# A change to a kernel

A Trainium2 kernel in raw Bass. Each change is traced through the code before it is run; then its result is given, and at the end why.

## The inputs

From the reference program:

~~~python
D_MODEL = 2048
BATCH = 1
SEQ = 256
DEPTH = 1
DEC_BATCH = 8
DEC_SEQ = 4
PAST_LEN = 1024
PAGE_SIZE = 128
MLSTM_HEADS = 8
MLSTM_DH = 128
MLSTM_W = MLSTM_HEADS * MLSTM_DH
MLSTM_CHUNK = 64
MOBA_HEADS = 8
MOBA_DH = 128
MOBA_W = MOBA_HEADS * MOBA_DH
MOBA_BLOCK = 256
MOBA_TOPK = 3
MOBA_QCHUNK = 32
N_MEM = 256
XATTN_HEADS = 4
XATTN_DH = 128
XATTN_W = XATTN_HEADS * XATTN_DH
D_FF = -(-8 * D_MODEL // (3 * 256)) * 256
NORM_EPS = 1e-6
IN_SPLITS = (MLSTM_W, MLSTM_W, MLSTM_W, MLSTM_W, 2 * MLSTM_HEADS, MOBA_W, MOBA_W, MOBA_W, D_MODEL, D_MODEL)
IN_WIDTH = sum(IN_SPLITS)
IN_OFFSETS = tuple(sum(IN_SPLITS[:i + 1]) for i in range(len(IN_SPLITS) - 1))
kernel_name = 'hybrid_mlstm_moba_xattn_decode_step'
~~~

The reference program's inputs, by name, type and shape:

~~~text
x_prompt: float32 [1, 256, 2048]
x_sample: float32 [8, 4, 2048]
cache_k: float32 [1, 80, 128, 8, 128]
cache_v: float32 [1, 80, 128, 8, 128]
cache_mem_k: float32 [1, 8, 256, 4, 128]
cache_mem_v: float32 [1, 8, 256, 4, 128]
state_C: float32 [1, 8, 8, 128, 128]
state_n: float32 [1, 8, 8, 128]
state_m: float32 [1, 8, 8]
page_table: int32 [8, 8]
mem_prompt: float32 [1, 256, 2048]
norm_mix: float32 [1, 2048]
w_in: float32 [1, 2048, 11280]
b_if: float32 [1, 16]
mh_gain: float32 [1, 1024]
w_proj_m: float32 [1, 1024, 2048]
w_proj_a: float32 [1, 1024, 2048]
w_out: float32 [1, 2048, 2048]
norm_xattn: float32 [1, 2048]
norm_mem: float32 [1, 2048]
w_xq: float32 [1, 2048, 512]
w_xk: float32 [1, 2048, 512]
w_xv: float32 [1, 2048, 512]
w_xo: float32 [1, 512, 2048]
norm_ffn: float32 [1, 2048]
w_ffn_gate: float32 [1, 2048, 5632]
w_ffn_up: float32 [1, 2048, 5632]
w_ffn_down: float32 [1, 5632, 2048]
norm_final: float32 [2048]
~~~

## The kernel

This version passes the check below. Parts that the changes do not touch are left out, as marked.

~~~python
import numpy as np
import concourse.bass as bass
from concourse import mybir
from contextlib import ExitStack
F32 = mybir.dt.float32
F32R = mybir.dt.float32r
I32 = mybir.dt.int32
ACT = mybir.ActivationFunctionType
ALU = mybir.AluOpType
AX = mybir.AxisListType.X
ds = bass.ds
P = 128
D = 2048
KT = D // P
TP, NB, TS = 256, 8, 4
NS = NB * TS
NT = TP + NS
# ... lines 18 to 25 left out
OWN = NS - TS
# ... lines 27 to 38 left out
CONST = dict(ident=128, cadd=384, cdist=384, sadd=32, tri=128, tris=32, lastp=128, lasts=32,
             bmask=8, lastm=8, slopes=8, rank=4, sel=32)
CW = sum(CONST.values())
def constants():
    at = np.arange(P)
    c = {}
    c["ident"] = np.eye(P)
    late = at[:, None] - at[None, :]
    tri = np.where(late >= 0, 0.0, NEG)
    c["cadd"] = np.concatenate([tri, np.zeros((P, P)), tri], 1)
    c["cdist"] = np.concatenate([np.where(late >= 0, -late, NEG), -(late + P), np.where(late >= 0, -late, NEG)], 1)
    s = np.arange(NS)
    same = s[:, None] // TS == s[None, :] // TS
    c["sadd"] = np.where(same & (s[:, None] >= s[None, :]), 0.0, NEG)
    c["tri"] = (at[:, None] <= at[None, :]) * 1.0
    c["tris"] = (same & (s[:, None] <= s[None, :])) * 1.0
# ... lines 55 to 61 stand in the diff
    c["rank"] = np.repeat(np.arange(1.0, BLOCKS + 1)[None], P, 0)
    blob = np.zeros((P, CW), np.float32)
    o = 0
    for name, w in CONST.items():
        blob[:c[name].shape[0], o:o + w] = c[name]
        o += w
    row = np.arange(P)
    m, z, i, t = row // 32, row // 16 % 2, row // 4 % 4, row % 4
    up = slope[4 * z + m]
    dec = np.full((P, DEC), NEG, np.float32)
    col = np.arange(SCOLS)
    dec[:, :SCOLS] = -up[:, None] * (PAST + t[:, None] - (128 * (col // 32) + col % 32)[None] + -32 * i[:, None])
    own = np.arange(TS)[None]
    dec[:, SCOLS + OWN:SCOLS + NS] = np.where((own <= t[:, None]) & (i[:, None] == 0), -up[:, None] * (t[:, None] - own), NEG)
# ... lines 76 to 79 left out
class Phase:
    def __init__(self, plan, iters, units, convs, tiles, slots=range(10 ** 3)):
# ... lines 82 to 92 left out
        assert iters == 1 or (convs % 2 == 0 and tiles % 2 == 0)
# ... lines 94 to 114 left out
def hold(eng, sem, value):
    if not (isinstance(value, int) and value <= 0):
        eng.wait_ge(sem, value)
        eng.nop(nofuse=True)
class Chain:
# ... lines 120 to 125 left out
    def end(self, n):
        assert self.k == self.per, (self.k, self.per)
# ... lines 128 to 132 left out
    def sync(self):
        self.eng.wait_ge(self.sem, self.i * self.per + (self.base + self.k))
def build(nc, a, o):
# ... lines 136 to 158 left out
    with ctx:
        arena_at = (nc.sbuf_base + 31) // 32 * 32
        top = [arena_at]
        def at(name, shape, offset, dt=F32):
            return nc.alloc_sbuf_tensor_at(name, shape, dt, offset=offset)
        def put(name, shape, dt=F32):
            off = top[0]
            n = 4 * int(np.prod(shape[1:]))
            top[0] = off + (n + 31) // 32 * 32
            assert top[0] <= nc.sbuf_usable_end, (name, top[0])
            return at(name, shape, off, dt)
# ... lines 170 to 174 left out
        xT_at = top[0]
        xT = put("xT", [P, KT, NT])
        xn_at = top[0]
        xh, xl = put("xn_hi", [P, KT, NT], F32R), put("xn_lo", [P, KT, NT], F32R)
        xn_end = top[0]
        blob_at = top[0]
# ... lines 181 to 184 left out
        K = {}
        off = 0
        for name, w in CONST.items():
            K[name] = blob[:, off:off + w]
            off += w
        ident = K["ident"]
        free0 = top[0]
        hmh, hml = put("hm_hi", [P, H, NT], F32R), put("hm_lo", [P, H, NT], F32R)
        ha0 = top[0]
        hah, hal = put("ha_hi", [P, H, NT], F32R), put("ha_lo", [P, H, NT], F32R)
        s0 = top[0]
        xuh, xul = at("x_first_hi", [P, KT, NT], free0, F32R), at("x_first_lo", [P, KT, NT], xT_at, F32R)
        xs = at("x_with_gain", [P, KT, NT], xn_at + 4 * KT * NT)
        top[0] = ha0
        htmp = put("m_htmp", [P, 2, NT])
        gT = at("m_gT", [16, NT], ha0)
        arow = at("m_arow", [H, 2, NT], ha0)
        gtok = put("m_gtok", [P, 3, 16])
        lf, btok, atok, m0tok, mt = [put(f"m_{n}", [P, 3, H]) for n in ("lf", "b", "a", "m0", "mt")]
        aT = put("m_aT", [H, NT])
        m0bc = put("m_m0bc", [P, NB * H])
        n0T, nnew = put("m_n0T", [P, 64]), put("m_nnew", [P, 64])
        nP = put("m_nP", [P, H])
        noutS, noutP = put("m_noutS", [64, P]), put("m_noutP", [H, P])
# ... lines 209 to 215 stand in the diff
        kw = put("m_kw", [P, 2, 2, P])
        gm, g, ng, wprev, emm, wend, den, rden, rd2, ss, sc = [put(f"m_s{n}", [P, 3, 2]) for n in range(11)]
        decay = put("m_decay", [P, 2, NB])
        gl8, qn8, wsel = put("m_gl8", [32, 2, NB]), put("m_qn8", [32, 2, NB]), put("m_wsel", [32, 2, NB])
        qn = put("m_qn", [32, 2])
        mqpad = at("m_qpad", [P, 2, NB * (NS + TS)], xT_at + 32 * NT)
# ... lines 222 to 227 stand in the diff
        aq, ak, av = [at(f"a_{n}T", [P, 2, NT], xT_at + 4 * 2 * NT * i) for i, n in enumerate("qkv")]
        top[0] += 3 * 4 * 2 * NT
        moba_p = top[0]
        pX, pXT = put("a_P", [P, 2, 384]), put("a_PT", [P, 2, 384])
        kst, vst = put("a_kst", [P, 3, 2, P]), put("a_vst", [P, 3, 2, P])
        arm, asum = put("a_max", [P, 2, 2]), put("a_sum", [P, 2, 2])
        atmp = put("a_tmp", [P, 2, TP])
        moba_end = top[0]
        top[0] = s0 + 4 * (2 * H * NS + H * P)
        qown = put("d_q_own", [P, 2 * (H * NS // 2 + NS // 2)])
        dtab = put("d_table", [P, SCOLS + OWN + NS])
        gather, pick = K["tri"], K["lastp"]
        top[0] = (top[0] + 31) // 32 * 32
        assert top[0] <= moba_p
        top[0] = moba_p
# ... lines 243 to 251 left out
        assert top[0] <= s0 + 4 * KT * NT
        top[0] = s0 + 4 * KT * NT
        pm_w = put("w_pm_raw", [P, H * 256])
        raw.append(pm_w)
        assert top[0] <= moba_end
        top[0] = moba_end
        W = put("d_q_blocks", [P, 2 * (H * 2 * NS + NS // 2)])
        ptab = put("d_pages", [1, NB * PAGES], I32)
        gates = at("x_all_gates", [P, KT, NT], free0)
        U = at("x_um", [P, KT, NT], xT_at)
        sg = at("x_gates", [P, 2, NT], blob_at + 4 * CONST["ident"])
        assert 2 * NT <= CONST["cadd"] + CONST["cdist"]
        top[0] = s0
        U2 = put("x_u", [P, KT, NT])
        ut = at("x_tmp", [P, NT], moba_end)
        top[0] = s0
        memT = put("c_memT", [P, KT, MEM])
        behind = top[0]
        top[0] = behind + 4 * XH * NT
# ... lines 271 to 273 left out
        top[0] = free0
        mxh, mxl = put("c_mem_hi", [P, KT, MEM], F32R), put("c_mem_lo", [P, KT, MEM], F32R)
        mms, mr, mu = [put(f"c_mem_{n}", [P, MEM]) for n in ("ms", "r", "u")]
        assert top[0] <= s0
        top[0] = s0
        mkT, mvT = put("c_mkT", [P, XH, MEM]), put("c_mvT", [P, XH, MEM])
        mKt, mVt = put("c_mKtok", [P, 2, XH * DH]), put("c_mVtok", [P, 2, XH * DH])
        assert top[0] <= behind
        top[0] = xn_at
# ... lines 283 to 285 left out
        ctxh, ctxl = [at(f"c_ctx_{n}", [P, XH, NT], free0 + i * 4 * XH * NT, F32R) for i, n in enumerate(("hi", "lo"))]
        xmx, xsm = put("c_max", [P, XH, 2]), put("c_sum", [P, XH, 2])
        smx, ssm = put("c_smax", [P, 2]), put("c_ssum", [P, 2])
        assert top[0] <= xn_end
        top[0] = behind
        xq = put("c_qT", [P, XH, NT])
        xDP, xPTs = put("c_Ps", [P, 2, MEM]), put("c_PTs", [P, 4, P])
        xqpad = put("c_qpad", [P, NB, XH * (NS + TS)])
        top[0] = free0
# ... lines 295 to 298 left out
        assert top[0] <= nc.sbuf_usable_end
        top[0] = xn_at
# ... lines 301 to 303 left out
        assert top[0] <= xn_end
        B = [ctx.enter_context(nc.psum_tensor(f"bank{b}", [P, 512], F32)) for b in range(8)]
        G = B[0:2]
# ... lines 307 to 309 left out
        def sems(prefix, names):
            return [sem(prefix + n) for n in names.split()]
        const_in, ones_set, params_in, outs = sems("", "const_in ones_set params_in small_outputs_stored")
        landed = [sem(f"raw_landed{s}") for s in range(RING)]
        slot_read = [sem(f"slot_read{s}") for s in range(RING)]
        hi_ready, gemm_done = sems("", "hi_ready gemm_done")
        evac_done = [sem(f"evac_done{b}") for b in range(2)]
        x_in = [sem(f"x_chunk_in{c}") for c in range(4)]
        x0_hi, x0_sq, x0_lo, x0_r, x0_fhi, x0_flo, x0_g, x0_v, gains_in = sems(
            "x0_", "first_hi squares first_lo scaled hi lo gates_scaled v_scaled gains_in")
        sq_ready, sq_used, ms_ready, ln_ready, r_ready, nh_ready, xn_ready = sems(
            "norm_", "squares_summed sum_spread ms_ready ln_ready r_ready hi_ready xn_ready")
        c_exp, c_xm = sems("c_", "exponents_of_head xo_tile_done")
        dch, ach, pch = sems("", "dve_order act_order pool_order")
        g_step = sem("gate_step_done")
        g_t, g_tok, g_abs, g_lf, g_cum, g_a, g_aT, g_aTs = range(1, 9)
        (m_mem, m_zero, m_arow, m_s1, m_g, m_em, m_w, m_ktr, m_kc, m_gl, m_gls, m_we, m_sw, m_s2, m_swt, m_kw,
         m_vx, m_s3, m_hs, m_sq, m_ms, m_sc, m_hsr, m_s4, m_tmp, m_hi, m_lo, m_cadd, m_cp, m_cdec, m_c0in, m_c0s,
         m_cps, m_vtr, m_vc, m_n, m_nt, m_no) = sems("m_", "buffers_set m0_zeroed arow scores g_ready em_ready "
            "w_ready k_transposed k_copied glast_psum glast_exponents wend_ready sw_ready sw_transposed swt_copied "
# ... lines 330 to 335 stand in the diff
        (d_tab, d_pg, d_q, d_step, d_l, d_rl, d_ptr, d_ptc, d_pv, d_va, d_ht, d_h,
         d_hi, d_lo) = sems("d_", "table_in pages_in q_ready step_of_batch_done "
            "p_summed rsum_ready p_transposed pt_copied pv h_rows h_transposed h_ready h_hi h_lo")
        mem_in = sem("c_memory_in")
        x_u, x_uhi, x_ulo, x_back = sems("x_", "u_ready u_hi u_lo loaded_again")
        kv_landed = [sem(f"pages_landed{r}") for r in range(4)]
        kv_read = [sem(f"pages_read{q}") for q in range(2)]
        pm_landed, pm_read = sems("pm_", "landed read")
        landed.append(pm_landed)
        slot_read.append(pm_read)
        (c_kvt, c_kvc, c_out, c_step, c_pv, c_sc, c_st, c_rows, c_sstep, c_spv, c_ctx, c_chi, c_clo, c_xo) = sems("c_",
# ... lines 347 to 350 left out
        f_a, f_hi, f_lo, f_g, f_e, f_sqs, f_squ = sems("f_", "a_ready hi lo gate_scaled gate_exponents squares squares_added")
        y_gain, y_x, y_t, y_ev, y_sq, y_step, y_dve, y_act, y_out = sems("y_",
# ... lines 353 to 361 left out
        def like(half, src):
            k, c = src.shape[1:]
# ... lines 364 to 376 left out
        def _(sp):
# ... lines 378 to 380 left out
            def load(ph, i, u, dst, src):
                s = ph.slot(u)
                hold(sp, slot_read[s], ph.reads(i, u))
                sp.dma_start(dst, src).then_inc(landed[s], 16)
# ... lines 385 to 407 left out
            sp.dma_start(ptab[:], a["page_table"].rearrange("b n -> (b n)").unsqueeze(0)).then_inc(d_pg, 16)
# ... lines 409 to 510 left out
        def _(gp):
# ... lines 512 to 516 left out
            nc.gpsimd.memset(mV[:], 1.0).then_inc(m_mem, 1)
# ... lines 518 to 550 left out
            gp.dma_start(o["m_sample"].rearrange("l b h -> (l b) h"), mt[TS - 1:NS:TS, 2, :]).then_inc(outs, 16)
# ... lines 552 to 624 left out
        def _(act):
            ac = Chain(act, ach)
            def hi(ph, i, u, c, src):
                act.wait_ge(landed[ph.slot(u)], ph.landed(i, u))
                wait(act, gemm_done, ph.conv(i, c - 1))
                nc.scalar.activation(like(wh[ph.half(c)], src), src, ACT.Copy).then_inc(hi_ready, 1)
# ... lines 631 to 643 left out
            def gates_out():
                act.wait_ge(gemm_done, 1)
                nc.scalar.activation(gT[:], G[0][0:16, 0:NT], ACT.Copy).then_inc(evac_done[0], 1)
# ... lines 647 to 651 left out
            def x_hi(c):
                act.wait_ge(x0_r, c + 1)
                nc.scalar.activation(xh[:, 4 * c:4 * c + 4, :], xs[:, 4 * c:4 * c + 4, :], ACT.Copy).then_inc(x0_fhi, 1)
# ... lines 655 to 669 left out
            def mo_evac(i, t):
                u, hh = t // 2, t % 2
                act.wait_ge(gemm_done, p_mo.conv(i, t + 1))
                src = G[p_mo.bank(t)]
                nc.scalar.activation((av, aq, ak)[u][:, hh, :], src[:, 0:NT], ACT.Copy,
                                     scale=SCALE if u == 1 else 1.0).then_inc(evac_done[p_mo.bank(t)], 1)
            def ml_evac(i, t):
                u, hh = t // 2, t % 2
                act.wait_ge(gemm_done, p_ml.conv(i, t + 1))
                src = G[p_ml.bank(t)][:, 0:NT]
                if u == 3:
                    ins = nc.scalar.activation(mo[:, hh, :], src, ACT.Exp, scale=-1.0)
                else:
                    ins = nc.scalar.activation((mv, mq, mk)[u][:, hh, :], src, ACT.Copy, scale=SCALE if u == 2 else 1.0)
                ins.then_inc(evac_done[p_ml.bank(t)], 1)
            def ml_attn(p, j):
# ... lines 686 to 694 left out
                if j == 1:
                    act.wait_ge(m_gls, p + 1)
                    nc.scalar.activation(wend[:], wend[:], ACT.Exp).then_inc(m_we, 1)
                    nc.scalar.activation(decay[:], decay[:], ACT.Exp).then_inc(m_we, 1)
                    act.wait_ge(m_ktr, p + 1)
                    for hh in range(2):
                        src = tok3(B[7 - hh])
                        nc.scalar.activation(mK[:, 0:2, hh, :], src[:, 0:2, :], ACT.Copy)
                        nc.scalar.activation(mK[0:32, 2, hh, :], src[0:32, 2, :], ACT.Copy).then_inc(m_kc, 1)
                if j == 2:
                    act.wait_ge(m_s2, p + 1)
                    for hh in range(2):
# ... lines 707 to 712 stand in the diff
                    ac.run(nc.scalar.activation(ss[:], ss[:], ACT.Ln))
                    ac.sync()
                    nc.scalar.activation(ss[:], ss[:], ACT.Exp, scale=-0.5).then_inc(m_sc, 1)
                if j == 5:
                    act.wait_ge(m_tmp, 2 * p + 2)
                    nc.scalar.activation(hmh[:, ds(2 * p, 2), :], htmp[:], ACT.Copy).then_inc(m_hi, 1)
            def ml_body(i, gemm, attn):
                for j in range(8):
                    if gemm:
# ... lines 722 to 727 left out
                    if not gemm and j < 6:
# ... lines 729 to 733 left out
                            ml_evac(i - 1, 6 + j)
                        ml_attn(i - 1, j)
                    if gemm and j == 5:
                        act.wait_ge(m_vtr, i + 1)
# ... lines 738 to 743 stand in the diff
            with act.Fori(1, 4) as i:
                ac.loop(i - 1, 1)
                ml_body(i, True, True)
            ac.loop(3, 1)
            ml_body(4, False, True)
            ac.end(4)
            def tok_copy(transposed, n, banks, dst, copied):
                act.wait_ge(transposed, n)
                for hh in range(2):
                    src = tok3(banks[hh])
                    nc.scalar.activation(dst[:, 0:2, hh, :], src[:, 0:2, :], ACT.Copy)
                    last = nc.scalar.activation(dst[0:32, 2, hh, :], src[0:32, 2, :], ACT.Copy)
                last.then_inc(copied, 1)
            def mo_attn(p, j):
# ... lines 758 to 769 left out
                if j == 3:
                    act.wait_ge(a_ptr, p + 1)
                    for hh in range(2):
                        last = nc.scalar.activation(pXT[:, hh, :], B[4 + hh][:, 0:384], ACT.Copy)
                    last.then_inc(a_ptc, 1)
                if j == 4:
                    act.wait_ge(a_tmp, p + 1)
                    nc.scalar.activation(hah[:, ds(2 * p, 2), 0:TP], atmp[:], ACT.Copy).then_inc(a_hi, 1)
# ... lines 778 to 781 left out
            def mo_body(i, gemm, attn):
                for j in range(6):
                    if gemm and attn:
# ... lines 785 to 787 left out
                    if not gemm and j == 2:
# ... lines 789 to 796 left out
            def a_copy(dst, src):
                return nc.scalar.activation(dst, src, ACT.Copy)
            def gate_evac(ph, i, t, dst=None):
                act.wait_ge(gemm_done, ph.conv(i, t + 1))
                nc.scalar.activation(sg[:, t:t + 1, :] if dst is None else dst, G[ph.bank(t)][:, 0:NT].unsqueeze(1), ACT.Exp, scale=-1.0).then_inc(evac_done[ph.bank(t)], 1)
            def pm_hi(b, j):
                act.wait_ge(pm_landed, b * 16 + 16)
                wait(act, gemm_done, p_gm.conv(b, 1 + j))
                nc.scalar.activation(like(wh[p_gm.half(2 + j)], pm_src(j)), pm_src(j), ACT.Copy).then_inc(hi_ready, 1)
# ... lines 806 to 818 left out
            def rows_out(b):
                act.wait_ge(d_pv, b + 1)
                act.wait_ge(d_rl, b + 1)
                nc.scalar.activation(hrow[:], B[4][:, 0:2 * P], ACT.Copy, scale=drl[:]).then_inc(d_va, 1)
# ... lines 823 to 846 left out
            def second_half(b, last):
# ... lines 848 to 857 left out
                if last:
                    pa_hi(0, 0)
                    act.wait_ge(d_h, NB)
                    a_copy(hah[:, :, TP:NT], hsd[:]).then_inc(d_hi, 1)
# ... lines 862 to 884 left out
            def g_hi(dst, src, gain, k):
                nc.scalar.activation(dst[:, k, :], src[:, k, :], ACT.Copy, scale=gains[:, gain + k:gain + k + 1]).then_inc(nh_ready, 1)
# ... lines 887 to 1025 left out
            for q in range(2):
                cols = slice(q * (D // 2), (q + 1) * (D // 2))
                nc.scalar.activation(yout[:, 1, cols], yout[:, 1, cols], ACT.Copy, scale=yr[:, 1:2]).then_inc(y_act, 1)
        @block.vector
        def _(dve):
            dc = Chain(dve, dch)
            def lo(ph, i, u, c, src):
                dve.wait_ge(hi_ready, ph.conv(i, c + 1))
                nc.vector.tensor_tensor(like(wl[ph.half(c)], src), src, like(wh[ph.half(c)], src).bitcast(F32),
                                        ALU.subtract).then_inc(slot_read[ph.slot(u)], 1)
# ... lines 1036 to 1058 left out
            def x_scale(c):
                at_ = slice(4 * c, 4 * c + 4)
                nc.vector.tensor_tensor(xs[:, at_, :], xs[:, at_, :], xrb[:].unsqueeze(1).broadcast_to([P, 4, NT]), ALU.mult).then_inc(x0_r, 1)
            def x_lo(c):
# ... lines 1063 to 1065 left out
                nc.vector.tensor_tensor(xl[:, at_, :], xs[:, at_, :], xh[:, at_, :].bitcast(F32), ALU.subtract).then_inc(x0_flo, 1)
            def first_step(j):
# ... lines 1068 to 1088 left out
                if j == 3:
                    by_r(mv, (0, 1)).then_inc(x0_v, 1)
# ... lines 1091 to 1096 left out
                if j == 4:
# ... lines 1098 to 1102 left out
                    nc.vector.scalar_tensor_tensor(lf[:], gtok[:, :, H:2 * H], 0.0, lf[:], ALU.min, ALU.subtract).then_inc(g_step, 1)
# ... lines 1104 to 1109 left out
                if j == 6:
# ... lines 1111 to 1115 left out
                    nc.vector.tensor_tensor(atok[:], gtok[:, :, 0:H], btok[:], ALU.subtract).then_inc(g_step, 1)
# ... lines 1117 to 1125 left out
            def ml_arow(p):
                dve.wait_ge(m_mem, 2)
                for hh in range(2):
                    dve.wait_ge(evac_done[p_ml.bank(2 + hh)], p_ml.evacs(p, 2 + hh) + 1)
                nc.vector.tensor_copy(mqpad[:].rearrange("p h (b c) -> p h b c", c=NS + TS)[:, :, :, 0:TS],
                                      mq[:, :, TP:NT].rearrange("p h (b c) -> p h b c", c=TS))
# ... lines 1132 to 1139 stand in the diff
                    half = C0[:, hh, 4 * q:4 * q + 4, :].rearrange("p b v -> p (b v)")
                    last = nc.vector.tensor_tensor(half, half, B[4 + q][:, :], ALU.add)
                last.then_inc(m_cadd, 1)
            def ml_attn(p, j):
                pair = ds(2 * p, 2)
                if j == 0:
                    dve.wait_ge(m_s1, p + 1)
                    dc.run(nc.vector.tensor_copy(qc[:], B[6][:, 0:2 * P]))
                    dc.run(nc.vector.tensor_tensor(qn8[:], B[6][0:32, 256:272].rearrange("p (h b) -> p h b", b=NB),
                                                   K["bmask"][0:32].unsqueeze(1).broadcast_to([32, 2, NB]), ALU.mult))
                    for hh in range(2):
                        A = B[4 + hh]
                        dc.run(nc.vector.tensor_tensor_reduce(out=X[:, hh, 0:P], in0=A[:, 0:P], in1=K["cadd"][:, 0:P], scale=1.0,
                                                              scalar=NEG, op0=ALU.add, op1=ALU.max, accum_out=gm[:, 0, hh:hh + 1]))
                        dc.run(nc.vector.tensor_tensor_reduce(out=X[:, hh, P:384], in0=A[:, 0:TP], in1=K["cadd"][:, P:384], scale=1.0,
                                                              scalar=NEG, op0=ALU.add, op1=ALU.max, accum_out=gm[:, 1, hh:hh + 1]))
                        dc.run(nc.vector.tensor_tensor_reduce(out=X[0:32, hh, 384:416], in0=A[0:32, TP:NT], in1=K["sadd"][0:32], scale=1.0,
# ... lines 1157 to 1161 left out
                    dc.run(nc.vector.tensor_tensor(wprev[:], m0tok[:, :, pair], g[:], ALU.subtract))
                    dc.run(nc.vector.tensor_tensor(mt[:, :, pair], btok[:, :, pair], g[:], ALU.add))
                    dc.run(nc.vector.tensor_tensor(gl8[:], g[0:32, 2, :].unsqueeze(2).broadcast_to([32, 2, NB]),
                                                   K["lastm"][0:32].unsqueeze(1).broadcast_to([32, 2, NB]), ALU.mult))
# ... lines 1166 to 1168 left out
                if j == 1:
                    dve.wait_ge(m_gl, p + 1)
                    dc.run(nc.vector.tensor_tensor(wend[:, 0:2, :], atok[:, 0:2, pair], B[4][:, 0:2].unsqueeze(1).broadcast_to([P, 2, 2]), ALU.subtract))
                    dc.run(nc.vector.tensor_tensor(wend[0:32, 2, :], atok[0:32, 2, pair], B[4][0:32, 2:4], ALU.subtract))
                    nc.vector.tensor_tensor(decay[:], m0v[:, pair, :], B[4][:, 4:20].rearrange("p (h b) -> p h b", b=NB), ALU.subtract).then_inc(m_gls, 1)
# ... lines 1174 to 1177 left out
                if j == 2:
                    dve.wait_ge(m_we, 2 * p + 2)
                    dve.wait_ge(m_kc, 2 * p + 2)
                    for hh in range(2):
                        dc.run(nc.vector.tensor_scalar(wsel[:, hh, :], K["bmask"][0:32], wend[0:32, 2, hh:hh + 1], None, ALU.mult))
                    for hh in range(2):
# ... lines 1184 to 1190 stand in the diff
                    for hh in range(2):
                        dc.run(nc.vector.tensor_scalar(tq[:, hh, :], B[6][0:32, hh * P:(hh + 1) * P], wprev[0:32, 2, hh:hh + 1], None, ALU.mult))
                    dve.wait_ge(evac_done[p_ml.bank(7)], p_ml.evacs(p, 7) + 1)
                    dve.wait_ge(evac_done[p_ml.bank(6)], p_ml.evacs(p, 6) + 1)
                    dc.run(nc.vector.tensor_scalar(mo[:], mo[:], 1.0, None, ALU.add))
                    dc.sync()
# ... lines 1197 to 1202 stand in the diff
                        N = B[2 + hh]
                        dc.run(nc.vector.tensor_copy(hs[:, 0:2, hh, :], N[:, 0:2 * (P + 1)].rearrange("p (r c) -> p r c", c=P + 1)))
                        dc.run(nc.vector.tensor_tensor(hs[0:32, 2, hh, 0:P], tq[:, hh, :], N[0:32, 258:386], ALU.add))
                        last = nc.vector.tensor_tensor(hs[0:32, 2, hh, P:P + 1], qn[:, hh:hh + 1], N[0:32, 386:387], ALU.add)
# ... lines 1207 to 1233 left out
                    nc.vector.tensor_tensor(hs[:, :, :, 0:P], hs[:, :, :, 0:P], sc[:].unsqueeze(3).broadcast_to([P, 3, 2, P]), ALU.mult).then_inc(m_hsr, 1)
# ... lines 1235 to 1240 left out
                if j == 6:
                    dve.wait_ge(m_hi, p + 1)
                    nc.vector.tensor_tensor(hml[:, pair, :], htmp[:], hmh[:, pair, :].bitcast(F32), ALU.subtract).then_inc(m_lo, 1)
                if j == 7:
                    dve.wait_ge(m_lo, p + 1)
                    dve.wait_ge(m_cps, 16 * p + 16)
            def ml_body(i, gemm, attn):
# ... lines 1248 to 1253 stand in the diff
                        first_step(j)
                    if not gemm and j < 6:
                        lo(p_mo, 0, j // 2, j, src256(p_mo.slot(j // 2), j % 2))
                    if attn:
# ... lines 1258 to 1268 left out
            def mo_attn(p, j):
                pair = ds(2 * p, 2)
                if j == 2:
                    dve.wait_ge(a_s1, p + 1)
                    for hh in range(2):
                        dc.run(nc.vector.scalar_tensor_tensor(pX[:, hh, :], K["cdist"], K["slopes"][:, ds(2 * p + hh, 1)], B[2 + hh][:, 0:384],
# ... lines 1275 to 1281 left out
                    nc.vector.tensor_copy(qs[:, pair, :], aq[:, :, TP:NT])
                    nc.vector.tensor_copy(ks[:, pair, :], ak[:, :, TP:NT]).then_inc(a_qs, 1)
# ... lines 1284 to 1290 left out
                if j == 4:
# ... lines 1292 to 1294 left out
                    nc.vector.tensor_tensor(hal[:, pair, 0:TP], atmp[:], hah[:, pair, 0:TP].bitcast(F32), ALU.subtract).then_inc(a_lo, 1)
            def mo_body(i, gemm):
                for j in range(6):
                    if gemm:
# ... lines 1299 to 1330 left out
            def pm_lo(b, j):
                dve.wait_ge(hi_ready, p_gm.conv(b, 3 + j))
                nc.vector.tensor_tensor(like(wl[p_gm.half(2 + j)], pm_src(j)), pm_src(j),
                                        like(wh[p_gm.half(2 + j)], pm_src(j)).bitcast(F32), ALU.subtract).then_inc(pm_read, 1)
# ... lines 1335 to 1373 left out
            def rows_in(b):
                dve.wait_ge(d_ht, b + 1)
                heads = B[5][:, 0:264].rearrange("p (z c) -> p z c", c=132)[:, :, 0:P].rearrange("p z (m c) -> p z m c", c=32)[:, :, :, 0:TS]
                nc.vector.tensor_copy(hsd[:, :, ds(b * TS, TS)].rearrange("p (z m) t -> p z m t", z=2), heads).then_inc(d_h, 1)
# ... lines 1378 to 1403 left out
            def second_half(b, last):
# ... lines 1405 to 1412 left out
                if last:
# ... lines 1414 to 1416 left out
                    nc.vector.tensor_tensor(hal[:, :, TP:NT], hsd[:], hah[:, :, TP:NT].bitcast(F32), ALU.subtract).then_inc(d_lo, 1)
# ... lines 1418 to 1468 left out
            def u_lo(q):
                dve.wait_ge(x_uhi, q + 1)
                nc.vector.tensor_tensor(xl[:, 4 * q:4 * q + 4, :], U2[:, 4 * q:4 * q + 4, :], xh[:, 4 * q:4 * q + 4, :].bitcast(F32),
                                        ALU.subtract).then_inc(x_ulo, 1)
# ... lines 1473 to 1479 left out
            def add_to_x(ph, i, t, conv, m):
                dve.wait_ge(gemm_done, ph.conv(i, conv + 1))
                nc.vector.tensor_tensor(xT[:, m, :], xT[:, m, :], G[ph.bank(t)][:, 0:NT].unsqueeze(1), ALU.add).then_inc(evac_done[ph.bank(t)], 1)
# ... lines 1483 to 1562 left out
            nc.vector.tensor_copy(xqpad[:].rearrange("p b (h c) -> p b h c", c=NS + TS)[:, :, :, 0:TS],
                                  xq[:, :, TP:NT].rearrange("p h (b t) -> p b h t", t=TS)).then_inc(d_q, 1)
# ... lines 1565 to 1591 left out
            nc.vector.tensor_tensor(xDP[:], xDP[:], ssm[:].unsqueeze(2).broadcast_to([P, 2, MEM]), ALU.mult).then_inc(c_sstep, 1)
# ... lines 1593 to 1605 left out
            for q in range(2):
                dve.wait_ge(c_pv, q + 1)
                nc.vector.tensor_copy(octx[:, 2 * q:2 * q + 2, 0:TP], B[6 + q][:].rearrange("p (h c) -> p h c", c=TP)).then_inc(c_ctx, 1)
                dve.wait_ge(c_chi, q + 1)
                nc.vector.tensor_tensor(ctxl[:, 2 * q:2 * q + 2, :], octx[:, 2 * q:2 * q + 2, :],
                                        ctxh[:, 2 * q:2 * q + 2, :].bitcast(F32), ALU.subtract).then_inc(c_clo, 1)
# ... lines 1612 to 1649 left out
            def up_lo(f, i):
                dve.wait_ge(f_hi, i + (1 + f * (FH // 2)))
                nc.vector.tensor_tensor(fal[:, ds(i * 2, 2), :], fa[:], fah[:, ds(i * 2, 2), :].bitcast(F32), ALU.subtract).then_inc(f_lo, 1)
# ... lines 1653 to 1756 left out
        def _(pe):
            mm = nc.tensor.matmul
            def tile(ph, i, u, c, t, n=NT, x_sem=None, x0=0, x=None):
                tile_hi(ph, i, u, c, t, n, x_sem, x0, x)
                tile_lo(ph, i, u, c, t, n, x)
# ... lines 1762 to 1779 left out
            def one(out, lhsT, rhs, start=True, stop=True):
                return mm(out, lhsT, rhs, start=start, stop=stop)
            def tr(out, src):
                n = src.shape[0]
                return nc.tensor.transpose(out, src, ident[0:n, 0:n])
# ... lines 1785 to 1805 left out
            def first_step(j):
                if j == 2:
                    pe.wait_ge(x0_g, 1)
                    pe.wait_ge(m_mem, 1)
                    tr(B[2][:, 0:16], gT[:, 0:P])
                    tr(B[2][:, 16:32], gT[:, P:TP])
                    tr(B[2][0:32, 32:48], gT[:, TP:NT]).then_inc(g_step, 1)
                if j == 4:
                    pe.wait_ge(g_step, g_lf)
                    one(B[2][:, 48:56], K["tri"], lf[:, 0, :])
                    one(B[2][:, 56:64], ones[:], lf[:, 0, :], stop=False)
                    one(B[2][:, 56:64], K["tri"], lf[:, 1, :], start=False)
                    one(B[2][0:32, 64:72], K["tris"][0:32], lf[0:32, 2, :]).then_inc(g_step, 1)
                if j == 6:
                    pe.wait_ge(g_step, g_a)
                    tr(B[2][0:8, 72:72 + P], atok[:, 0, :])
                    tr(B[2][0:8, 72 + P:72 + TP], atok[:, 1, :])
                    tr(B[2][0:8, 72 + TP:72 + NT], atok[0:32, 2, :]).then_inc(g_step, 1)
                if j == 7:
                    pe.wait_ge(g_step, g_aTs)
            n0v = n0T[:].rearrange("p (b h) -> p h b", h=H)
            def rows(banks, src, n):
                for hh in range(2):
                    tr(banks[hh][:, 0:P], src[:, hh, 0:P])
# ... lines 1830 to 1835 stand in the diff
                    pe.wait_ge(evac_done[p_ml.bank(4)], p_ml.evacs(p, 4) + 1)
# ... lines 1837 to 1842 stand in the diff
                        one(B[2 + hh][0:32, 384:416], mq[:, hh, TP:NT], mk[:, hh, TP:NT])
                        one(B[4 + hh][:, 0:NT], ones[0:H, :], arow[:, hh, :])
                        last = one(B[6][0:32, 256 + 8 * hh:264 + 8 * hh], mq[:, hh, TP:NT], n0v[:, ds(2 * p + hh, 1), :].rearrange("p a b -> p (a b)"))
                    for hh in range(2):
                        for b in range(NB):
                            m = b % GROUPS
                            last = one(B[6][m * NS:(m + 1) * NS, hh * P:(hh + 1) * P], mqpad[:, hh, b * NS:(b + 1) * NS], C0[:, hh, b, :],
                                       start=b < GROUPS, stop=b >= GROUPS)
                    last.then_inc(m_s1, 1)
                if j == 1:
                    pe.wait_ge(m_g, p + 1)
                    rows((B[7], B[6]), mk, 0).then_inc(m_ktr, 1)
                    one(B[4][:, 0:2], K["lastp"], g[:, 1, :])
                    one(B[4][0:32, 2:4], K["lasts"][0:32], g[0:32, 2, :])
                    one(B[4][:, 4:20], ones[0:32, :], gl8[:].rearrange("p h b -> p (h b)")).then_inc(m_gl, 1)
                if j == 2:
                    pe.wait_ge(m_gls, p + 1)
                    pe.wait_ge(m_kc, 2 * p + 2)
                    for hh in range(2):
                        pe.wait_ge(m_sw, 2 * p + hh + 1)
                        for r in range(3):
                            tr(B[4 + hh][:, r * P:(r + 1) * P], X[:, hh, r * P:(r + 1) * P])
                        tr(B[4 + hh][0:32, 384:416], X[0:32, hh, 384:416])
                    one(B[6][0:32, 0:2 * P], K["sel"], qc[:]).then_inc(m_s2, 1)
# ... lines 1867 to 1872 stand in the diff
                        one(N[:, 129:258], swt[:, hh, P:2 * P], mV[:, 0, hh, :], stop=False)
                        one(N[:, 129:258], swt[:, hh, 2 * P:3 * P], mV[:, 1, hh, :], start=False)
                        one(N[0:32, 258:387], swt[0:32, hh, 384:416], mV[0:32, 2, hh, :])
                    for hh in range(2):
                        one(B[7][:, 129 * hh:129 * hh + 129], kw[:, 0, hh, :], mV[:, 0, hh, :], stop=False)
# ... lines 1878 to 1891 stand in the diff
                        tr(B[2 + hh][:, P:TP], hs[:, 1, hh, 0:P])
                        last = tr(B[2 + hh][:, TP:NT], hs[0:32, 2, hh, 0:P])
                    last.then_inc(m_s4, 1)
                if j == 5:
                    pe.wait_ge(m_tmp, 2 * p + 2)
                    pe.wait_ge(m_cadd, 2 * p + 2)
            def ml_body(i, gemm, attn):
                for j in range(8):
                    if attn:
                        ml_attn(i - 1, j)
                    if gemm and attn:
                        tile(p_ml, i, j // 2, j, j)
                    elif gemm and 1 <= j < 6:
                        tile(p_ml, 0, j // 2, j, j, x=(xuh, xul))
                    elif gemm and j >= 6:
                        tile(p_ml, 0, j // 2, j, j, x_sem=x0_flo)
                    if gemm and not attn:
                        first_step(j)
                    if not gemm and j < 6:
                        tile(p_mo, 0, j // 2, j, j)
                    if gemm and j == 4:
# ... lines 1913 to 1919 stand in the diff
            ml_body(4, False, True)
            pe.wait_ge(m_n, 4)
            pe.wait_ge(m_tmp, 8)
            tr(B[2][0:64, 0:P], nnew[:])
            tr(B[2][0:H, P:2 * P], nP[:]).then_inc(m_nt, 1)
            def mo_attn(p, j):
                if j == 1:
                    pe.wait_ge(evac_done[p_mo.bank(0)], p_mo.evacs(p, 0) + 1)
                    pe.wait_ge(evac_done[p_mo.bank(1)], p_mo.evacs(p, 1) + 1)
                    rows((B[4], B[5]), av, 0).then_inc(a_vtr, 1)
                if j == 2:
# ... lines 1931 to 1933 left out
                    for hh in range(2):
                        one(B[2 + hh][:, 0:P], aq[:, hh, 0:P], ak[:, hh, 0:P])
                        last = one(B[2 + hh][:, P:384], aq[:, hh, P:TP], ak[:, hh, 0:TP])
                    last.then_inc(a_s1, 1)
                    rows((B[7], B[6]), ak, 0).then_inc(a_ktr, 1)
                if j == 3:
                    pe.wait_ge(a_vc, p + 1)
                    pe.wait_ge(a_pn, p + 1)
                    for hh in range(2):
                        for r in range(3):
                            last = tr(B[4 + hh][:, r * P:(r + 1) * P], pX[:, hh, r * P:(r + 1) * P])
                    last.then_inc(a_ptr, 1)
                if j == 4:
                    pe.wait_ge(a_kc, p + 1)
                    pe.wait_ge(a_ptc, p + 1)
                    for hh in range(2):
                        c = hh * TP
                        one(B[6][:, c:c + TP], vst[:, 0, hh, :], pXT[:, hh, 0:TP], stop=False)
                        last = one(B[6][:, c + P:c + TP], vst[:, 1, hh, :], pXT[:, hh, TP:384], start=False)
# ... lines 1953 to 1956 left out
            def mo_body(i, gemm, attn):
                for j in range(6):
                    if attn:
                        mo_attn(i - 1, j)
                    if gemm and attn:
                        tile(p_mo, i, j // 2, j, j)
                    if not gemm and j == 2:
                        tile_hi(p_gm, 0, 0, 0, 0)
                    if not gemm and j == 4:
# ... lines 1966 to 2004 left out
            def p_transposes(b):
                hold(pe, d_step, b * D_STEPS + d_p)
                one(B[6][:, 0:1], gather, dsum[:]).then_inc(d_l, 1)
# ... lines 2008 to 2010 left out
                one(B[3][0:NS, PAGES * NS:(PAGES + 1) * NS], DP[:, SCOLS:], pick[:, 0:32]).then_inc(d_ptr, 1)
# ... lines 2012 to 2260 left out
def kernel(**inputs):
# ... lines 2262 to 2268 left out
    rows = [np.asarray(inputs.pop(name)).reshape(-1, P) for name in ("norm_mix", "norm_xattn", "norm_mem", "norm_ffn")]
# ... lines 2270 to 2290 left out
~~~

## The check

Each version is built for the chip and then run in the instruction-level simulator with its race detector on. The run must end, and the outputs must be finite and agree with the reference within bounds. A version can fail by a data race, a semaphore race, a deadlock, NaN or inf, wrong values, a read of memory that it has not written, or a refusal by the build. The simulator fills memory that was never written with NaN and refuses most reads of bytes that still belong to an earlier tile.

## Change 1, to the kernel above

~~~diff
--- before.py
+++ after.py
@@ -55,7 +55,7 @@
     c["lastp"] = np.repeat((at == P - 1)[:, None] * 1.0, P, 1)
     c["lasts"] = (same & (s[:, None] % TS == TS - 1)) * 1.0
     c["sel"] = (at[:, None] % NS == s[None, :]) * 1.0
-    c["bmask"] = (s[:, None] // TS == np.arange(NB)[None, :]) * 1.0
+    c["bmask"] = np.tile((s[:, None] // TS == np.arange(NB)[None, :]) * 1.0, (3, 1))
     c["lastm"] = (s[:, None] == TS * np.arange(NB)[None, :] + TS - 1) * 1.0
     slope = 2.0 ** (-8.0 * np.arange(1, H + 1) / H)
     c["slopes"] = np.repeat(slope[None], P, 0)
@@ -209,7 +209,7 @@
         mq, mk, mv, mo = [put(f"m_{n}T", [P, 2, NT]) for n in "qkvo"]
         mK, mV = put("m_Ktok", [P, 3, 2, P]), put("m_Vtok", [P, 3, 2, P + 1])
         C0 = put("m_C0", [P, 2, NB, P])
-        vexp = put("m_vexp", [32, NB, P])
+        vexp = put("m_vexp", [96, NB, P], F32R)
         xrb, xmsb, xub = [at(f"x_{n}", [P, NT], top[0] + 4 * NT * q) for q, n in enumerate(("r", "ms", "u_"))]
         X, swt = put("m_X", [P, 2, 416]), put("m_SwT", [P, 2, 416])
         hs = put("m_hs", [P, 3, 2, P + 1])
@@ -222,6 +222,9 @@
         qc, tq = at("m_qc", [P, 2 * P], xT_at + 40 * NT), put("m_tq", [32, 2, P])
         cP = put("m_cP", [P, 2, P + 1])
         ntA = put("m_ntA", [P, 2, NB])
+        v3 = put("m_v_three", [96, 2, P], F32R)
+        assert top[0] <= nc.sbuf_usable_end
+        k3, kws = at("m_k_three", [96, 2, P], xT_at + 44 * NT, F32R), at("m_k_weighted", [32, 2, P], xT_at + 48 * NT)
         top[0] = s0
         qs, ks = put("a_qs", [P, H, NS]), put("a_ks", [P, H, NS])
         Vs = put("a_Vs", [NS, H, P])
@@ -330,6 +333,8 @@
             "kw_ready vexp_ready numerators numerators_copied squares meansq rstd h_scaled "
             "h_transposed tmp_ready h_hi h_lo c_added cp_ready c_decayed c_in c_stored cp_stored v_transposed v_copied "
             "n_ready n_transposed n_out_ready")
+        m_v3, m_k3 = sems("m_", "v_three k_three_step_done")
+        k3_w, k3_rows, k3_hi, k3_lo = range(1, 5)
         (a_s1, a_x, a_p, a_pn, a_ptr, a_ptc, a_pv, a_tmp, a_hi, a_lo, a_ktr, a_kc, a_vtr, a_vc, a_ks, a_vs, a_vcp, a_qs) = sems(
             "a_", "scores x_ready p_ready p_scaled p_transposed pt_copied pv tmp_ready h_hi h_lo k_transposed k_copied "
             "v_transposed v_copied k_stored v_stored v_sample_copied q_sample_copied")
@@ -707,6 +712,8 @@
                         nc.scalar.activation(swt[:, hh, 0:384], B[4 + hh][:, 0:384], ACT.Copy)
                         nc.scalar.activation(swt[0:32, hh, 384:416], B[4 + hh][0:32, 384:416], ACT.Copy).then_inc(m_swt, 1)
                 if j == 3:
+                    act.wait_ge(m_k3, p * 4 + k3_rows)
+                    nc.scalar.activation(k3[:], B[6][0:96, 256:512].rearrange("p (h c) -> p h c", h=2), ACT.Copy).then_inc(m_k3, 1)
                     act.wait_ge(m_hs, p + 1)
                     nc.scalar.activation(sqb, hs[:, :, :, 0:P], ACT.Square).then_inc(m_sq, 1)
                     act.wait_ge(m_ms, p + 1)
@@ -738,6 +745,7 @@
                         for hh in range(2):
                             src = tok3(B[6 + hh])
                             nc.scalar.activation(mV[:, 0:2, hh, 0:P], src[:, 0:2, :], ACT.Copy)
+                            nc.scalar.activation(v3[:, hh, :], src[0:96, 2, :], ACT.Copy)
                             nc.scalar.activation(mV[0:32, 2, hh, 0:P], src[0:32, 2, :], ACT.Copy).then_inc(m_vc, 1)
             act.wait_ge(m_mem, 1)
             ml_body(0, True, False)
@@ -1132,8 +1140,13 @@
                 for hh in range(2):
                     nc.vector.tensor_scalar(arow[:, hh, :], aT[:], ident[0:H, ds(2 * p + hh, 1)], None, ALU.mult).then_inc(m_arow, 1)
             def vexp_of(hh):
-                nc.vector.tensor_tensor(vexp[:], mV[0:32, 2, hh, 0:P].unsqueeze(1).broadcast_to([32, NB, P]),
-                                        wsel[:, hh, :].unsqueeze(2).broadcast_to([32, NB, P]), ALU.mult).then_inc(m_vx, 1)
+                nc.vector.tensor_tensor(vexp[:], v3[:, hh, :].bitcast(F32).unsqueeze(1).broadcast_to([96, NB, P]),
+                                        K["bmask"][0:96].unsqueeze(2).broadcast_to([96, NB, P]), ALU.mult).then_inc(m_vx, 1)
+            def v_low(i):
+                dve.wait_ge(m_vc, 2 * i + 2)
+                for hh in range(2):
+                    last = nc.vector.tensor_tensor(v3[32:64, hh, :], B[6 + hh][32:64, 2 * P:3 * P], v3[32:64, hh, :].bitcast(F32), ALU.subtract)
+                last.then_inc(m_v3, 1)
             def c_add(p, hh):
                 dve.wait_ge(m_cdec, 2 * p + hh + 1)
                 for q in range(2):
@@ -1184,7 +1197,8 @@
                         for r in range(2):
                             last = nc.vector.tensor_scalar(kw[:, r, hh, :], mK[:, r, hh, :], wend[:, r, hh:hh + 1], None, ALU.mult)
                     last.then_inc(m_kw, 1)
-                    dc.sync()
+                    nc.vector.tensor_tensor(kws[:], mK[0:32, 2, :, :], wend[0:32, 2, :].unsqueeze(2).broadcast_to([32, 2, P]), ALU.mult).then_inc(m_k3, 1)
+                    dve.wait_ge(m_v3, p + 1)
                     vexp_of(0)
                     dve.wait_ge(m_s2, p + 1)
                     dve.wait_ge(m_em, 2 * p + 2)
@@ -1197,6 +1211,9 @@
                     dc.run(nc.vector.reciprocal(mo[:], mo[:]))
                     dc.run(nc.vector.tensor_tensor(qn[:], qn[:], wprev[0:32, 2, :], ALU.mult))
                     dc.sync()
+                    dve.wait_ge(m_k3, p * 4 + k3_hi)
+                    nc.vector.tensor_tensor(k3[64:96], B[6][64:96, 256:512].rearrange("p (h c) -> p h c", h=2), k3[64:96].bitcast(F32),
+                                            ALU.subtract).then_inc(m_k3, 1)
                 if j == 3:
                     dve.wait_ge(m_s3, p + 1)
                     for hh in range(2):
@@ -1248,6 +1265,8 @@
                 if attn:
                     ml_arow(i - 1)
                 for j in range(8):
+                    if gemm and j == 6:
+                        v_low(i)
                     if gemm and (attn or j):
                         lo(p_ml, i, j // 2, j, src256(p_ml.slot(j // 2), j % 2))
                     if gemm and not attn:
@@ -1830,6 +1849,12 @@
                     tr(banks[hh][:, P:2 * P], src[:, hh, P:TP])
                     last = tr(banks[hh][0:32, 2 * P:3 * P], src[:, hh, TP:NT])
                 return last
+            def rows_of_v():
+                for hh in range(2):
+                    tr(B[6 + hh][:, 0:P], mv[:, hh, 0:P])
+                    tr(B[6 + hh][:, P:2 * P], mv[:, hh, P:TP])
+                    last = one(B[6 + hh][0:96, 2 * P:3 * P], mv[:, hh, TP:NT].unsqueeze(1).broadcast_to([P, 3, NS]), ident)
+                return last
             def ml_attn(p, j):
                 if j == 0:
                     pe.wait_ge(evac_done[p_ml.bank(5)], p_ml.evacs(p, 5) + 1)
@@ -1837,6 +1862,7 @@
                     pe.wait_ge(m_arow, 2 * p + 2)
                     pe.wait_ge(m_c0in, 32 * p + 32)
                     pe.wait_ge(m_vc, 2 * p + 2)
+                    pe.wait_ge(m_v3, p + 1)
                     for hh in range(2):
                         one(B[2 + hh][:, 0:P], mq[:, hh, 0:P], mk[:, hh, 0:P])
                         one(B[2 + hh][:, P:384], mq[:, hh, P:TP], mk[:, hh, 0:TP])
@@ -1867,6 +1893,8 @@
                 if j == 3:
                     pe.wait_ge(m_swt, 2 * p + 2)
                     pe.wait_ge(m_kw, p + 1)
+                    pe.wait_ge(m_k3, p * 4 + k3_w)
+                    one(B[6][0:96, 256:512], ident[0:32, 0:32].unsqueeze(1).broadcast_to([32, 3, 32]), kws[:].rearrange("p h c -> p (h c)")).then_inc(m_k3, 1)
                     for hh in range(2):
                         N = B[2 + hh]
                         one(N[:, 0:129], swt[:, hh, 0:P], mV[:, 0, hh, :])
@@ -1878,14 +1906,15 @@
                         one(B[7][:, 129 * hh:129 * hh + 129], kw[:, 1, hh, :], mV[:, 1, hh, :], start=False)
                         one(B[7][:, 258 + 8 * hh:266 + 8 * hh], mK[0:32, 2, hh, :], wsel[:, hh, :])
                     pe.wait_ge(m_vx, 2 * p + 1)
+                    pe.wait_ge(m_k3, p * 4 + k3_lo)
                     for q in range(2):
-                        last = one(B[4 + q][:, :], mK[0:32, 2, 0, :], vexp[:, 4 * q:4 * q + 4, :].rearrange("p b v -> p (b v)"))
+                        last = one(B[4 + q][:, :], k3[:, 0, :], vexp[:, 4 * q:4 * q + 4, :].rearrange("p b v -> p (b v)"))
                     last.then_inc(m_s3, 1)
                 if j == 4:
                     pe.wait_ge(m_vx, 2 * p + 2)
                     pe.wait_ge(m_cadd, 2 * p + 1)
                     for q in range(2):
-                        last = one(B[4 + q][:, :], mK[0:32, 2, 1, :], vexp[:, 4 * q:4 * q + 4, :].rearrange("p b v -> p (b v)"))
+                        last = one(B[4 + q][:, :], k3[:, 1, :], vexp[:, 4 * q:4 * q + 4, :].rearrange("p b v -> p (b v)"))
                     pe.wait_ge(m_hsr, p + 1)
                     for hh in range(2):
                         tr(B[2 + hh][:, 0:P], hs[:, 0, hh, 0:P])
@@ -1913,7 +1942,7 @@
                         pe.wait_ge(evac_done[p_ml.bank(0)], p_ml.evacs(i, 0) + 1)
                         pe.wait_ge(evac_done[p_ml.bank(1)], p_ml.evacs(i, 1) + 1)
                         pe.wait_ge(x0_v, 1)
-                        rows((B[6], B[7]), mv, 0).then_inc(m_vtr, 1)
+                        rows_of_v().then_inc(m_vtr, 1)
             ml_body(0, True, False)
             with pe.Fori(1, 4) as i:
                 ml_body(i, True, True)
~~~

### Trace

1. The diff, hunk by hunk.
 - `bmask`: tiled from 32 to 96 rows, still 8 columns.
 - `vexp`: from [32, NB, P] F32 to [96, NB, P] F32R.
 - New tiles `v3` (`put`), and `k3`, `kws` inside the `xT_at` region.
 - New semaphores `m_v3` and `m_k3`, with steps 1 to 4 per pair.
 - ACT j == 3: copies `B[6][0:96, 256:512]` into `k3`. ACT j == 5: copies 96 rows into `v3`.
 - DVE: `vexp_of` reads `v3`; `v_low` is new; j == 2 drops one `dc.sync()`, writes `kws`, waits on `m_v3`, and at its end waits for k3_hi and writes `k3[64:96]`.
 - PE: `rows_of_v` replaces `rows` for `mv`; j == 0 waits on `m_v3`; j == 3 stacks `kws` three times into B[6]; the state products use `k3`.

2. Arithmetic. `k3` rows 0:32 and 32:64 hold the rounded key, and rows 64:96 hold the remainder. `v3` holds rounded, remainder, rounded. Contracting 96 rows gives hi·hi + hi·lo + lo·hi, missing only lo·lo. The factor `wend` moves from `wsel` into `kws`. The mask is 0 or 1, so `vexp` loses nothing. Values are sound.

3. Space, with NT = 288. `mqpad` takes 2·8·36·4 = 2304 bytes, so 32·NT to 40·NT. `qc` takes 1024 of the next 1152 bytes. `k3` takes 1024 bytes from 44·NT and `kws` 1024 from 48·NT, inside the 64·NT of `xT`. The region also holds `xul`, read by body 0's tiles j = 1 to 5. The first `kws` write is in body 1 after `m_kc`, which follows PE's later transposes, so those reads are past.

4. Does `v3` reach a tile filled early, such as `ptab`? From `ha0`: the m tiles through the n outputs take 5952, `mq`..`mo` 9216, `mK` and `mV` 6176, `C0` 8192, `vexp` 4096, `X` and `swt` 6656, `hs` 3104, `kw` 2048, the eleven small tiles 352, then 64 + 192 + 32, `tq` 1024, `cP` 1056, `ntA` 64. That is 48224, so `v3` ends at 49248. `moba_end` is 18432 + 27456 = 45888, `W` adds 4224, and `ptab` starts at 50112. No overlap with `ptab`, and the space is already inside the old allocation.

5. Operand rules. Each DVE subtraction has one PSUM input. Start partitions 32 and 64 match between its operands. The matmul writes 96 partitions from 0, N ≤ 512, one bank. F32R meets F32R in the state products. ACT fills all 96 rows of `k3` and `v3` before DVE refines a third of them, so nothing unwritten is read.

6. The `v3` lifetime. ACT writes pair i's `v3` at j == 5 after `m_vtr`; PE raises that after j == 4's `pe.wait_ge(m_vx, 2 * p + 2)`, so `vexp_of(1)` of the former pair has finished. `v_low` waits for `m_vc` at 2i + 2: 2 in body 0, 6 in body 2, 8 in body 3. Body 4 has no gemm and runs none; its pair needs `m_v3` = 4, which body 3 supplied. PE's j == 0 wait keeps B[6] from being overwritten under `v_low`.

7. The `m_k3` chain. Pair 0: DVE 1, PE 2, ACT 3, DVE 4; pair 3 goes 13 to 16. Each increment follows a wait on the previous one, so no wait can be met by another. DVE stops for k3_hi at the end of j == 2 while ACT supplies it at j == 3. PE's j == 3 needs `m_swt` from ACT j == 2, which does not need DVE's stop. ACT's gemm lines at j == 3 are left out; the printed lines show no cycle.

8. The dropped `dc.sync()`. It made `wsel` safe for the old `vexp_of`. The new one reads `v3` and `bmask`, and `kws` reads `mK` and `wend`, covered by the `m_kc` and `m_we` waits. A sync adds no count, so the chain total stands.

9. Is the new write into B[6] clear of other users of that bank? PE at j == 3 waits on `m_swt` 2p+2, `m_kw` p+1, and `p * 4 + k3_w`, then writes `B[6][0:96, 256:512]`. The k3_w increment sits on the `kws` multiply. After it on DVE come `dve.wait_ge(m_v3, p + 1)`, `vexp_of(0)`, the `m_s2` and `m_em` waits, and then `tq[:, hh, :], B[6][0:32, hh * P:(hh + 1) * P]`. So DVE reads B[6], partitions 0 to 31, after the increment that releases PE.

10. Does another wait order them? `m_kw` comes even earlier than k3_w. `m_swt` comes from ACT after `act.wait_ge(m_s2, p + 1)`, copying B[4] and B[5]; it has no tie to `tq`. The j == 2 tile on PE needs only `lo` of c = 2 among DVE's j == 2 work, issued before this attention step. For p = 0: PE may pass with `m_swt` = 2, `m_kw` = 1, `m_k3` = 1, while DVE is still in `vexp_of(0)`, 1024 elements per partition, with `tq` to come.

11. The columns differ, 256:512 against 0:256, but the bank and quadrant 0 are the same. The Trainium skill's PSUM page says that a TensorE write and a VectorE read on one bank and 32-partition quadrant collide even at disjoint columns, and asks for a guard by bank. Previously B[6] was next written by the `mv` transposes after `m_hsr`, which follows `tq`; the new write comes before that point.

12. ACT's `k3[:]` read of `B[6][0:96, 256:512]` waits only for k3_rows, so it is also unordered with `tq`. The skill counts a ScalarE read against a VectorE read as a collision too. DVE's own later read waits for k3_hi and is ordered after ACT.

13. Weighing. Values, space, lifetimes and counts close. What remains is B[6], unguarded between `tq` on DVE and the stacking matmul on PE, in all four pairs. Timing may often keep them apart, since ACT's `swt` copies stand before the matmul, but no semaphore does. The forecast is a PSUM bank conflict reported as a data race.

Verdict before the run: it fails with a data race (chance of passing: 27 in 100).

### Result

The version was refused by the build.

~~~text
AssertionError: matmul: the stationary operand (lhsT) lowers to [[576, 128], [0, 3], [1, 32]], which must be a [K, M] pattern with exactly one free dimension (got 3 dims including the partition dim); slice or rearrange lhsT so its free dims merge (the compiler back end: "RHS AP can only have one free dimension")
  line 1946, in _: ml_body(0, True, False)
  line 1945, in ml_body: rows_of_v().then_inc(m_vtr, 1)
  line 1856, in rows_of_v: last = one(B[6 + hh][0:96, 2 * P:3 * P], mv[:, hh, TP:NT].unsqueeze(1).broadcast_to([P, 3, NS]), ident)
  line 1800, in one: return mm(out, lhsT, rhs, start=start, stop=stop)
~~~

## Trying a fix

The message's [[576, 128], [0, 3], [1, 32]] is the `lhsT` that change 1 passes in `rows_of_v`: `mv` rows of 2·288 = 576 elements over 128 partitions, a broadcast step of 0 counted 3 times, then 32 tokens. A stationary operand may have one free dimension, and step 0 cannot merge with step 1. The `ident[0:32, 0:32]` broadcast to [32, 3, 32] at j == 3 has the same slip. A repair can stack the three copies with plain stationary operands, each matmul writing one 32-partition output slice, as the `C0` products already do, with no new tile. The key matmul so rewritten writes quadrant 0 of B[6], where steps 9 to 12 hold: its release must follow `tq`. Placing the `kws` multiply after the `tq` loop supplies that order.

~~~diff
--- before.py
+++ after.py
@@ -1198,5 +1198,4 @@
                             last = nc.vector.tensor_scalar(kw[:, r, hh, :], mK[:, r, hh, :], wend[:, r, hh:hh + 1], None, ALU.mult)
                     last.then_inc(m_kw, 1)
-                    nc.vector.tensor_tensor(kws[:], mK[0:32, 2, :, :], wend[0:32, 2, :].unsqueeze(2).broadcast_to([32, 2, P]), ALU.mult).then_inc(m_k3, 1)
                     dve.wait_ge(m_v3, p + 1)
                     vexp_of(0)
@@ -1205,4 +1204,5 @@
                     for hh in range(2):
                         dc.run(nc.vector.tensor_scalar(tq[:, hh, :], B[6][0:32, hh * P:(hh + 1) * P], wprev[0:32, 2, hh:hh + 1], None, ALU.mult))
+                    nc.vector.tensor_tensor(kws[:], mK[0:32, 2, :, :], wend[0:32, 2, :].unsqueeze(2).broadcast_to([32, 2, P]), ALU.mult).then_inc(m_k3, 1)
                     dve.wait_ge(evac_done[p_ml.bank(7)], p_ml.evacs(p, 7) + 1)
                     dve.wait_ge(evac_done[p_ml.bank(6)], p_ml.evacs(p, 6) + 1)
@@ -1854,5 +1854,6 @@
                     tr(B[6 + hh][:, 0:P], mv[:, hh, 0:P])
                     tr(B[6 + hh][:, P:2 * P], mv[:, hh, P:TP])
-                    last = one(B[6 + hh][0:96, 2 * P:3 * P], mv[:, hh, TP:NT].unsqueeze(1).broadcast_to([P, 3, NS]), ident)
+                    for m in range(3):
+                        last = one(B[6 + hh][m * NS:(m + 1) * NS, 2 * P:3 * P], mv[:, hh, TP:NT], ident)
                 return last
             def ml_attn(p, j):
@@ -1895,5 +1896,7 @@
                     pe.wait_ge(m_kw, p + 1)
                     pe.wait_ge(m_k3, p * 4 + k3_w)
-                    one(B[6][0:96, 256:512], ident[0:32, 0:32].unsqueeze(1).broadcast_to([32, 3, 32]), kws[:].rearrange("p h c -> p (h c)")).then_inc(m_k3, 1)
+                    for m in range(3):
+                        last = one(B[6][m * NS:(m + 1) * NS, 256:512], ident[0:32, 0:32], kws[:].rearrange("p h c -> p (h c)"))
+                    last.then_inc(m_k3, 1)
                     for hh in range(2):
                         N = B[2 + hh]
~~~

Each stationary operand now has one free dimension, and the output slices start at partitions 0, 32 and 64. The `m_k3` chain still counts four per pair, since only the last slice increments it, and no space is added. Moving `kws` holds PE at j == 3 until `tq` is done; `tq` needs only `m_s2` from PE's j == 2, so no cycle closes. The risk left is a refusal or race hidden so far, around the F32R tiles or left-out lines. Chance of passing: 71 in 100.

The patched version passed the check.

The pass shows that the build takes the plain slices and that the whole patched version ends with values in bounds; it was not run on a chip. It cures the refusal and still stacks three copies. One matmul for each slice is one repair and not the only one: by the same rule, a stored operand whose 96 columns are contiguous would also have one free dimension. The moved `kws` multiply supplies the order that steps 9 to 12 found missing, but no run tested that hunk alone. It gives up the overlap of PE's j == 3 work with `vexp_of(0)` and `tq`.

## Why change 1 failed

The rule that decides the case is the build's own, quoted from the compiler back end in the message: the free dimensions of a stationary operand must merge into one. Before the change the two lines had no such risk. `rows` transposed `src[:, hh, TP:NT]`, a plain slice, and the stacking of `kws` did not exist. The second broadcast, at j == 3, would likely have been refused next; no run shows it.

On a chip. The build refuses this version, so no program exists and nothing reaches a chip.

The trace in hindsight. Step 5, the operand check, is where it went wrong. It tested the output of the stacking matmul ("96 partitions from 0, N ≤ 512, one bank") and the dtype pairing, but never wrote out the lhsT pattern. Step 1 rightly named both new matmuls, but no later step wrote out their stationary operands. Step 13 carried the gap on: it named B[6] as all that remained and forecast a data race, but the build refuses the version before any run.

Steps 9 to 12 describe a second fault, which no run shows because the build stopped first. The ordering argument stands on the printed lines, though part of `tile`, which PE runs between j == 2 and j == 3, is left out: the `kws` increment preceded `tq`'s read of B[6]. The patched version does not have it. There the `kws` multiply comes after both `tq` instructions on the Vector queue, which the Trainium skill's PSUM page calls strict FIFO, and PE waits for it by `pe.wait_ge(m_k3, p * 4 + k3_w)`. ACT's copy waits for the later k3_rows.

To carry over. When a change feeds a broadcast or rearranged view to a matmul as lhsT, write its [step, count] list and check that the free dimensions merge into one, before tracing any ordering.
